# A change to a kernel

A Trainium2 kernel in Tile for eight cores. Each change is traced through the code before it is run; then its result is given, and at the end why.

## The inputs

From the reference program:

~~~python
D_MODEL = 2048
BATCH = 1
SEQ = 256
DEPTH = 1
CHUNK = 64
Q_BLOCK = 128
MIX_WIDTH = D_MODEL
EPS = 1e-6
MLA_HEADS = 8
MLA_Q_LORA = 512
MLA_KV_LORA = 256
MLA_NOPE = 128
MLA_ROPE = 64
MLA_V = 128
ROPE_BASE = 10000.0
SB_HEADS = 8
SB_DIM = 64
FOX_HEADS = 8
FOX_DIM = 64
IN_SIZES = (MLA_Q_LORA, MLA_KV_LORA, MLA_ROPE, 3 * SB_HEADS * SB_DIM, 3 * FOX_HEADS * FOX_DIM, FOX_HEADS)
IN_WIDTH = MLA_Q_LORA + MLA_KV_LORA + MLA_ROPE + 3 * SB_HEADS * SB_DIM + 3 * FOX_HEADS * FOX_DIM + FOX_HEADS
OUT_SIZES = (MLA_HEADS * MLA_V, SB_HEADS * SB_DIM, FOX_HEADS * FOX_DIM)
D_FF = 4 * D_MODEL
kernel_name = 'hybrid_mla_stickbreak_fox_block'
_drawn_inputs = setup_float32
def setup_float32(seed: int = 0) -> dict:
    key = jax.random.key(0)
    ks = jax.random.split(key, 20)
    n = jax.random.normal
    f32 = jnp.float32
    L, D = DEPTH, D_MODEL
    return {
        'x': n(ks[0], (BATCH, SEQ, D), f32),
        'c': n(ks[1], (BATCH, D), f32),
        'w_ada': n(ks[2], (L, D, 6 * D), f32) * (0.5 * D ** -0.5),
        'b_ada': n(ks[3], (L, 6 * D), f32) * 0.01,
        'norm_mix': 1.0 + 0.02 * n(ks[4], (L, D), f32),
        'w_in': n(ks[5], (L, D, IN_WIDTH), f32) * D ** -0.5,
        'q_norm': 1.0 + 0.02 * n(ks[6], (L, MLA_Q_LORA), f32),
        'w_uq': n(ks[7], (L, MLA_Q_LORA, MLA_HEADS * (MLA_NOPE + MLA_ROPE)), f32) * MLA_Q_LORA ** -0.5,
        'kv_norm': 1.0 + 0.02 * n(ks[8], (L, MLA_KV_LORA), f32),
        'w_ukv': n(ks[9], (L, MLA_KV_LORA, MLA_HEADS * (MLA_NOPE + MLA_V)), f32) * MLA_KV_LORA ** -0.5,
        'b_forget': 0.1 * n(ks[10], (L, FOX_HEADS), f32),
        'out_norm': 1.0 + 0.02 * n(ks[11], (L, MIX_WIDTH), f32),
        'w_out': n(ks[12], (L, MIX_WIDTH, D), f32) * MIX_WIDTH ** -0.5,
        'norm_ffn': 1.0 + 0.02 * n(ks[13], (L, D), f32),
        'w_ff1': n(ks[14], (L, D, D_FF), f32) * D ** -0.5,
        'w_ff2': n(ks[15], (L, D_FF, D), f32) * D_FF ** -0.5,
        'final_norm': 1.0 + 0.02 * n(ks[16], (D,), f32),
    }
def setup_float32(seed=0):
    import zlib
    import numpy as np
    out = dict(_drawn_inputs(seed))
    spreads = {}
    factors = {'b_ada': 2.997,
     'norm_mix': 8.0,
     'q_norm': 8.0,
     'kv_norm': 8.0,
     'b_forget': 8.0,
     'out_norm': 21.845,
     'norm_ffn': 16.76,
     'final_norm': 24.563}
    for name, (base, spread) in spreads.items():
        noise = np.random.default_rng([zlib.crc32(name.encode()), seed]).standard_normal(out[name].shape)
        drawn = base * np.exp(spread * noise) if base else spread * noise
        out[name] = __import__('jax').numpy.asarray(drawn.astype(out[name].dtype))
    for name, factor in factors.items():
        out[name] = (out[name] * factor).astype(out[name].dtype)
    return out
def setup_inputs():
    return {k: jnp.asarray(v).astype(jnp.bfloat16) for k, v in setup_float32(0).items()}
~~~

## The kernel

This version passes the check below.

~~~python
from contextlib import ExitStack
import numpy as np
import concourse.bass as bass
import concourse.tile as tile
from concourse import mybir
CORES = ("core_a", "core_b", "hbm")
BF = mybir.dt.bfloat16
F16 = mybir.dt.float16
F32 = mybir.dt.float32
ACT = mybir.ActivationFunctionType
OP = mybir.AluOpType
AX = mybir.AxisListType
ET = mybir.EngineType
EPS = 1e-6
NEG = -1e30
def input_shard_spec():
    return {
        "w_uq": (None, None, CORES),
        "w_ukv": (None, None, CORES),
        "w_out": (None, None, CORES),
        "norm_mix": (None, CORES),
        "norm_ffn": (None, CORES),
        "w_ff1": (None, None, CORES),
        "w_ff2": (None, CORES, None),
        "final_norm": (CORES,),
        "b_forget": (None, CORES),
    }
def rope_table():
    pos = np.arange(256, dtype=np.float32)
    inv = np.float32(10000.0) ** (-np.arange(0, 64, 2, dtype=np.float32) / np.float32(64))
    ang = pos[:, None] * inv[None, :].astype(np.float32)
    c, s = np.cos(ang).T, np.sin(ang).T
    return np.concatenate([c, c, s, s], axis=0).astype(np.float16)
def gate_rows():
    m = np.zeros((8, 128), np.float16)
    m[np.arange(8), 120 + np.arange(8)] = 1.0
    return m
def kernel(tc: tile.TileContext, ins: dict, outs: list) -> None:
    nc = tc.nc
    out = outs[0]
    V, S, G, T = nc.vector, nc.scalar, nc.gpsimd, nc.tensor
    table = nc.inline_tensor(rope_table())
    gates = nc.inline_tensor(gate_rows())
    def mm(o, lhsT, rhs, start, stop):
        return T.matmul(o, lhsT, rhs, start=start, stop=stop, skip_group_check=True)
    with ExitStack() as late:
        late.enter_context(tc.manual_schedule(engines={ET.SP, ET.PE, ET.Activation, ET.DVE, ET.Pool}))
        sp = late.enter_context(tc.sbuf_pool(name="sb", bufs=1))
        pp = late.enter_context(tc.psum_pool(name="ps", bufs=4))
        def sb(shape, dt, name):
            return sp.tile(shape, dt, name=name, tag=name)
        early = tc.sbuf_pool(name="early", bufs=1)
        ep = early.__enter__()
        def eb(shape, dt, name, tag=None, bufs=1):
            return ep.tile(shape, dt, name=name, tag=tag or name, bufs=bufs)
        def acc(name, shape=(128, 512), dt=F32):
            return pp.tile(list(shape), dt, name=name, tag="acc")
        def tmp(name, shape=(128, 512), dt=F32):
            return pp.tile(list(shape), dt, name=name, tag="tmp")
        S.preload_act_table_set("natural_log_exp_and_others")
        cb = sb([128, 16], BF, "cb")
        S.dma_start(out=cb[:], in_=ins["c"][0].rearrange("(p k) -> p k", k=16))
        wukv = sb([128, 2, 256], BF, "wukv")
        S.dma_start(out=wukv[:], in_=ins["w_ukv"][0].rearrange("(k p) n -> p k n", p=128))
        vr = sb([14, 128], BF, "vr")
        pid = nc.sync.partition_id()
        pid_v = nc.vector.partition_id()
        pid_g = nc.gpsimd.partition_id()
        chain = []
        def after(d, i):
            tc.add_manual_dep(d.ins, i.ins.name,
                              mybir.DependencyInfo(mybir.DependencyClass.Sync, mybir.DependencyReason.DATA),
                              reason="keeps the DMA queues free for an exchange")
        def ld(o, i, depth=4, hold=None):
            d = nc.sync.dma_start(out=o, in_=i)
            if len(chain) >= depth:
                after(d, chain[-depth])
            if hold is not None:
                after(d, hold)
            chain.append(d)
            return d
        xo = sb([128, 2, 256], BF, "xo")
        nc.sync.dma_start(out=xo[:], in_=ins["x"][0].rearrange("(t p) n -> p t n", p=128)[:, :, bass.ds(pid * 256, 256)])
        wada = ins["w_ada"][0].rearrange("(p k) n -> p k n", k=16)
        def ada_tile(blk):
            return eb([128, 16, 256], BF, f"wa{blk}", tag="wa", bufs=4)
        def ada_load(blk, k0=0, k1=16, step=4, **kw):
            for k in range(k0, k1, step):
                ld(wa[blk][:, k:min(k + step, k1), :], wada[:, k:min(k + step, k1), bass.ds(pid * 256 + blk * 2048, 256)], **kw)
        wa = {b: ada_tile(b) for b in (1, 0)}
        pid_s = nc.scalar.partition_id()
        bada = ins["b_ada"][0].rearrange("(b n) -> b n", b=6)
        for j in range(2):
            S.dma_start(out=vr[2 + 6 * j:8 + 6 * j, :], in_=bada[:, bass.ds(pid_s * 256 + j * 128, 128)])
        S.dma_start(out=vr[0:2, :], in_=ins["norm_mix"][0].rearrange("(k p) -> k p", p=128))
        for k0, k1 in ((0, 8), (8, 13), (13, 16)):
            for b in (1, 0):
                ada_load(b, k0, k1, k1 - k0, depth=99)
        win = ins["w_in"][0].rearrange("(r j p) n -> p j r n", p=128, j=2)
        wm = eb([128, 2, 8, 128], BF, "wm")
        for j in range(2):
            ld(wm[:, j, :, :], win[:, j, :, bass.ds(pid * 128 + ((pid + 1) >> 3) * 2888, 128)], depth=99)
        w3 = eb([128, 2, 8, 384], BF, "w3")
        wuq = sb([128, 4, 256], BF, "wuq")
        gsel = sb([128, 1], F16, "gsel")
        vr2 = sb([4, 128], BF, "vr2")
        gr = sb([8, 128], BF, "gr")
        V.memset(gr[:], 1.0)
        bfg = sb([128, 1], BF, "bfg")
        cs = sb([128, 256], F16, "cs")
        wo = sb([128, 16, 256], BF, "wo")
        w1 = sb([128, 8, 2, 1024], BF, "w1")
        w1src = ins["w_ff1"][0].rearrange("(r j p) n -> p r j n", p=128, j=2)
        w2a = sb([128, 8, 1024], BF, "w2a")
        w2src = ins["w_ff2"][0].rearrange("(k p) n -> p k n", p=128)
        def w2_load(dst, n):
            for k in (0, 2, 4, 6):
                ld(dst[:, k:k + 2, (n % 2) * 512:(n % 2) * 512 + 512], w2src[:, k:k + 2, n * 512:(n + 1) * 512])
        def w3_load(j, hold):
            for r0 in (0, 4):
                ld(w3[:, j, r0:r0 + 4, :], win[:, j, r0:r0 + 4, bass.ds(pid * 384 + 832, 384)], hold=hold)
                hold = None
        def loads_attention(hold):
            ld(wuq[:, :, 0:192], ins["w_uq"][0].rearrange("(k p) n -> p k n", p=128), hold=hold)
            nc.sync.dma_start(out=cs[:], in_=table[:, :])
            wa[2] = ada_tile(2)
            ada_load(2, 0, 12)
        def wo_load(b, hold=None):
            if b:
                ld(wo[b * 64 - 64:b * 64, 8:16, :],
                   ins["w_out"][0, 512 + b * 512:1024 + b * 512, :].rearrange("(r p) n -> p r n", p=64), hold=hold)
                return
            for r0 in (0, 4):
                ld(wo[:, r0:r0 + 4, :], ins["w_out"][0, r0 * 128:r0 * 128 + 512, :].rearrange("(r p) n -> p r n", p=128))
        def loads_rest(hold):
            ada_load(2, 12, 16, hold=hold)
            wa[4] = ada_tile(4)
            ada_load(4)
            wo_load(0)
            wo_load(1)
            wo_load(2)
            wa[3] = ada_tile(3)
            ada_load(3, 0, 4)
        def w1_load(j, rs, hold=None):
            for r in rs:
                ld(w1[:, r, j, :], w1src[:, r, j, :], hold=hold)
                hold = None
        def loads_ffn(hold):
            w1_load(0, range(2, 8), hold)
            w1_load(1, range(8))
            w2_load(w2a, 0)
            w2_load(w2a, 1)
        def select(t, pat, base, mul, op, f):
            G.affine_select(out=t, in_=t, pattern=pat, compare_op=op, fill=f, base=base, channel_multiplier=mul)
        def const(shape, dt, name, fill, sel=()):
            t = sb(shape, dt, name)
            G.memset(t[:], fill)
            for a in sel:
                select(t[:], *a)
            return t
        a2s = sb([128, 8, 128], F16, "a2s")
        V.memset(a2s[:], 0.0)
        eps = sb([128, 1], F32, "eps")
        V.memset(eps[:], EPS)
        one1 = sb([128, 1], F32, "one1")
        V.memset(one1[:], 1.0)
        ones = sb([128, 128], BF, "ones")
        V.memset(ones[:], 1.0)
        ident = const([128, 128], BF, "ident", 1.0, [([[-1, 128]], 0, 1, OP.is_equal, 0.0)])
        ident16 = sb([128, 128], F16, "ident16")
        V.tensor_copy(ident16[:], ident[:])
        filler = a2s[:].rearrange("p s n -> p (s n)")[:, 0:256]
        ssx_all = sb([128, 8, 2], F32, "ssx_all")
        h_all = [sb([128, 8, 256], F16, f"h_all{j}") for j in range(2)]
        pg = sb([128, 8, 256], F16, "pg")
        ssp_all = sb([128, 2, 256], BF, "ssp_all")
        a2r = sb([128, 8, 128], F16, "a2r")
        ob_all = sb([128, 8, 256], BF, "ob_all")
        oa_all = sb([128, 8, 256], BF, "oa_all")
        ss_all = sb([128, 2, 256], BF, "ss_all")
        rs_all = [sb([128, 8, 256], BF, f"rs_all{h}") for h in range(2)]
        ss3_all = [sb([128, 8, 3], F32, f"ss3_all{h}") for h in range(2)]
        yfin = [sb([128, 8, 258], BF, f"yfin{h}") for h in range(2)]
        y_all = [t[:, :, 0:257] for t in yfin]
        fin = [t[:, :, 0:256] for t in yfin]
        shm_all = sb([128, 8, 2], BF, "shm_all")
        shared = [shm_all, ssx_all, *h_all, pg, ssp_all, a2r, ob_all, oa_all, ss_all, *rs_all, *ss3_all, *yfin]
        G.memset(ssp_all[:], 0.0)
        G.memset(ss_all[:], 0.0)
        with tc.collective(replica_groups=[list(range(8))], sems=25, shared_outs=[t[:] for t in shared]) as cc:
            sems = list(cc.sems)
            def send(dst, src, repeat=None, rearrange=None):
                sem = sems.pop(0)
                inc = cc.remote_dma_broadcast_einops(dst, src, remote_sem=sem, repeat=repeat, rearrange=rearrange)
                cc.wait_inc(sem, inc, acquire=[dst])
            GATHER = "R p f -> S p R f"
            SCATTER = "R p S f -> S p R f"
            ssx = sb([128, 2], F32, "ssx")
            for t in range(2):
                xj = sb([128, 256], BF, f"xj{t}")
                V.scalar_tensor_tensor(out=xj[:], in0=xo[:, t, :], scalar=1.0, in1=xo[:, t, :], op0=OP.mult, op1=OP.mult,
                                       accum_out=ssx[:, t:t + 1])
            send(ssx_all[:], ssx[:], repeat=GATHER)
            nones = const([128, 128], BF, "nones", -1.0)
            mcaus = const([128, 128], BF, "mcaus", 0.0, [([[-1, 128]], 0, 1, OP.is_ge, NEG)])
            mchunk = const([128, 128], BF, "mchunk", 0.0)
            G.memset(mchunk[0:64, 64:128], NEG)
            mstrict = const([128, 128], BF, "mstrict", 0.0, [([[1, 128]], 0, -1, OP.is_gt, NEG)])
            nrev = const([128, 128], BF, "nrev", -1.0, [([[-1, 128]], 0, 1, OP.is_ge, 0.0)])
            ptri = sb([128, 256], F16, "ptri")
            G.memset(ptri[:], 1.0)
            select(ptri[:, 0:128], [[1, 128]], 0, -1, OP.is_ge, 0.0)
            ce = sb([128, 16], F32, "ce")
            S.activation(ce[:], cb[:], ACT.Exp, scale=-1.0)
            V.tensor_scalar_add(ce[:], ce[:], 1.0)
            V.reciprocal(ce[:], ce[:])
            ca = sb([128, 16], F16, "ca")
            V.tensor_mul(ca[:], ce[:], cb[:])
            mps = acc("mps")
            def mod_steps(k0, k1):
                for k in range(k0, k1):
                    for j in range(4):
                        mm(mps[:, j:j + 1], wa[1 - j // 2][:, k, (j % 2) * 128:(j % 2) * 128 + 128], ca[:, k:k + 1],
                           k == 0 and j == 0, k == 15)
            mod_steps(0, 8)
            rx = sb([128, 2], F32, "rx")
            V.reduce_sum(rx[:], ssx_all[:].rearrange("p r t -> p t r"), axis=AX.X)
            S.activation(rx[:], rx[:], ACT.Ln, scale=1.0 / 2048, bias=eps[:])
            S.activation(rx[:], rx[:], ACT.Exp, scale=-0.5)
            S.dma_start(out=gr[0:4, :], in_=ins["q_norm"][0].rearrange("(k p) -> k p", p=128))
            S.dma_start(out=gr[4:6, :], in_=ins["kv_norm"][0].rearrange("(k p) -> k p", p=128))
            S.dma_start(out=vr2[2:4, :], in_=ins["norm_ffn"][0].rearrange("(k p) -> k p", p=128))
            S.dma_start(out=bfg[:], in_=ins["b_forget"][:, :].to_broadcast([128, 1]))
            S.dma_start(out=gsel[:], in_=gates[bass.ds(pid_s, 1), :].rearrange("o p -> p o"))
            onorm = ins["out_norm"]
            S.dma_start(out=vr2[0:1, :], in_=onorm[:, bass.ds(pid_s * 128, 128)])
            S.dma_start(out=vr2[1:2, :].rearrange("o (a n) -> o a n", a=2),
                        in_=onorm[:, 1024:2048].rearrange("o (a n) -> o a n", a=2)[:, :, bass.ds(pid_s * 64, 64)])
            xs = sb([128, 2, 256], F16, "xs")
            for t in range(2):
                V.tensor_scalar(xs[:, t, :], xo[:, t, :], rx[:, t:t + 1], None, op0=OP.mult)
            xsp = tmp("xsp", (128, 1024), F16)
            for j in range(2):
                for t in range(2):
                    T.transpose(xsp[:, j * 256 + t * 128:j * 256 + (t + 1) * 128], xs[:, t, j * 128:(j + 1) * 128], ident16[:])
            xsT = sb([128, 2, 256], F16, "xsT")
            V.tensor_copy(xsT[:], xsp[:, 0:512].rearrange("p (j n) -> p j n", j=2))
            vtp = tmp("vtp", (128, 1024), BF)
            T.transpose(vtp[:, 0:14], vr[:], ident[0:14, 0:14])
            vc = sb([128, 14], F32, "vc")
            V.tensor_copy(vc[:], vtp[:, 0:14])
            def bcol(b):
                return vc[:, 2 + b:14:6]
            madd = sb([128, 4], F32, "madd")
            V.tensor_scalar(madd[:, 0:2], bcol(1), 1.0, None, op0=OP.add)
            V.tensor_copy(madd[:, 2:4], bcol(0))
            mmul = sb([128, 4], F32, "mmul")
            V.memset(mmul[:, 2:4], 1.0 / 64)
            V.tensor_scalar(mmul[:, 0:2], vc[:, 0:2], 1.0 / 64, None, op0=OP.mult)
            mod_steps(8, 16)
            modc = sb([128, 4], F32, "modc")
            V.tensor_add(modc[:], mps[:, 0:4], madd[:])
            V.tensor_mul(modc[:], modc[:], mmul[:])
            def h_of(j):
                ho = sb([128, 256], F16, f"ho{j}")
                op = V.tensor_scalar(ho[:], xsT[:, j, :], modc[:, j:j + 1], modc[:, 2 + j:3 + j], op0=OP.mult, op1=OP.add)
                send(h_all[j][:], ho[:], repeat=GATHER)
                return op
            w3_load(0, h_of(0))
            w3_load(1, None)
            xop = tmp("xop", (128, 1024), BF)
            for j in range(2):
                for t in range(2):
                    T.transpose(xop[:, j * 256 + t * 128:j * 256 + (t + 1) * 128], xo[:, t, j * 128:(j + 1) * 128], ident[:])
            xoT = sb([128, 2, 256], F32, "xoT")
            V.tensor_copy(xoT[:], xop[:, 0:512].rearrange("p (j n) -> p j n", j=2))
            h_of(1)
            rot = sb([128, 128], BF, "rot")
            G.memset(rot[:], 0.0)
            rh = rot[0:64, :]
            for a in [([[-1, 128]], 0, 1, OP.not_equal, 1.0),
                                                   ([[-1, 128]], 96, 1, OP.not_equal, 1.0)]:
                select(rh, *a)
            select(rot[0:64, 64:128], [[-1, 64]], -32, 1, OP.not_equal, -1.0)
            twice = const([128, 128], BF, "twice", 0.0)
            for base in (0, 64, -64):
                select(twice[:], [[-1, 128]], base, 1, OP.not_equal, 1.0)
            blk = const([128, 128], BF, "blk", 0.0)
            G.memset(blk[0:64, 0:64], 1.0)
            G.memset(blk[64:128, 64:128], 1.0)
            ones8 = const([128, 128], BF, "ones8", 0.0)
            G.memset(ones8[0:8, :], 1.0)
            fones = const([128, 128], BF, "fones", 1.0)
            G.memset(fones[:, 0:64], 0.0)
            epsb = const([128, 1], F32, "epsb", EPS)
            G.memset(epsb[64:128, :], 0.0)
            q3 = [sb([128, 256], F16, f"q3{i}") for i in range(2)]
            k3 = [sb([128, 256], F16, f"k3{i}") for i in range(2)]
            for t in (*q3, *k3):
                G.memset(t[64:128, :], 0.0)
            tsel = sb([128, 130], BF, "tsel")
            G.memset(tsel[:], 0.0)
            G.memset(tsel[0:4, 0:1], 0.5)
            G.memset(tsel[0:6, 1:130], 1.0)
            G.memset(tsel[0:4, 1:130], 0.0)
            vb = const([128, 4, 128], BF, "vb", 0.0)
            warm = tmp("warm")
            for i in range(15):
                mm(warm[:, 0:256], ident16[:], filler, i == 0, i == 14)
            KS = [(j, r) for j in range(2) for r in range(8)]
            pm = acc("pm")
            p3 = [acc(f"p3{i}") for i in range(3)]
            p3.append(tmp("p3b"))
            def pm_step(k):
                j, r = KS[k]
                mm(pm[:, 0:256], wm[:, j, r, :], h_all[j][:, r, :], k == 0, k == 15)
            def p3_step(k, i):
                j, r = KS[k]
                if i < 2:
                    mm(p3[i][:, 0:256], w3[:, j, r, i * 128:(i + 1) * 128], h_all[j][:, r, :], k == 0, k == 15)
                    return
                for t in range(2):
                    mm(p3[2 + t][:, 0:128], w3[:, j, r, 256:384], h_all[j][:, r, t * 128:(t + 1) * 128], k == 0, k == 15)
            for k in range(8):
                pm_step(k)
            vtg = tmp("vtg", (128, 1024), BF)
            T.transpose(vtg[:, 0:8], gr[:], ident[0:8, 0:8])
            gc = sb([128, 8], F32, "gc")
            V.tensor_copy(gc[:], vtg[:, 0:8])
            gown = sb([128, 1], F32, "gown")
            V.tensor_copy(gown[:], gc[:, bass.ds(pid_v, 1)])
            nbf = sb([128, 1], F32, "nbf")
            V.tensor_scalar(nbf[:], bfg[:], -1.0, None, op0=OP.mult)
            for k in range(4):
                for i in range(3):
                    p3_step(k, i)
            for k in range(8, 16):
                pm_step(k)
            pmb = sb([128, 256], F16, "pmb")
            last = V.tensor_scalar(pmb[:], pm[:, 0:256], gown[:], None, op0=OP.mult)
            send(pg[:], pmb[:], repeat=GATHER)
            loads_attention(last)
            sqp = sb([128, 256], BF, "sqp")
            S.square(sqp[:], pm[:, 0:256])
            for k in (4, 5, 6, 7, 8, 9):
                if k == 6:
                    sst = tmp("sst")
                    mm(sst[:, 0:256], ones[:], sqp[:], True, True)
                    sso = sb([1, 2, 256], BF, "sso")
                    S.copy(sso[:, 0, :], sst[0:1, 0:256])
                    V.tensor_sub(sso[:, 1, :], sst[0:1, 0:256], sso[:, 0, :])
                    send(ssp_all[0:8], sso[:], repeat="R p a f -> S (R p) a f")
                for i in range(3):
                    p3_step(k, i)
            vtp2 = tmp("vtp2", (128, 1024), BF)
            T.transpose(vtp2[:, 0:4], vr2[:], ident[0:4, 0:4])
            vc2 = sb([128, 4], F32, "vc2")
            V.tensor_copy(vc2[:], vtp2[:, 0:4])
            for i in range(3):
                for k in range(10, 16):
                    p3_step(k, i)
            G.tensor_scalar(wuq[:, :, 192:224], wuq[:, :, 160:192], -1.0, None, op0=OP.mult)
            G.tensor_copy(wuq[:, :, 224:256], wuq[:, :, 128:160])
            puts = []
            def put(eng, pid_e, i, half, t):
                src = p3[i][:, t * 128:(t + 1) * 128] if i < 2 else p3[2 + t][:, 0:128]
                rows = slice(64 * t, 64 * t + 64)
                dst = a2s[rows, bass.ds((pid_e * 6 + 2 * i + half) & 7, 1), :]
                op = (V.tensor_copy if eng is V else S.copy)(dst, src[64 * half:64 * half + 64, :].unsqueeze(1))
                for o, e, u in puts:
                    if e is not eng and u == t:
                        tc.declare_no_dep(op.ins, o.ins, reason="different slots")
                puts.append((op, eng, t))
                return op
            for t in range(2):
                for half in range(2):
                    put(V, pid_v, 0, half, t)
                    put(S, pid_s, 1, half, t)
            for half in range(2):
                put(V, pid_v, 2, half, 0)
                s2 = put(S, pid_s, 2, half, 1)
            last = s2
            send(a2r[:], a2s[:], rearrange=SCATTER)
            loads_rest(last)
            TILES = ((0, 128), (128, 256))
            st = tmp("st")
            gt = acc("gt")
            rp = tmp("rp")
            kps = acc("kps")
            qps = acc("qps")
            vps = acc("vps")
            z = tmp("z")
            fs = tmp("fs")
            for t in range(2):
                mm(gt[:, t:t + 1], pg[:, 7, t * 128:(t + 1) * 128], gsel[:], t == 0, True)
            mm(gt[:, 256:512], rot[:], pg[:, 6, :], False, True)
            for a in range(2):
                mm(st[:, 256:512], tsel[:, 2:130], ssp_all[:, a, :], a == 0, a == 1)
            for k in range(4):
                mm(rp[:, 0:256], wuq[:, k, 128:256], pg[:, k, :], k == 0, k == 3)
            rkb = sb([128, 256], F32, "rkb")
            S.activation(rkb[:], st[:, 256:512], ACT.Ln, scale=4096.0 / 256, bias=eps[:])
            S.activation(rkb[:], rkb[:], ACT.Exp, scale=-0.5)
            rk = sb([128, 256], F16, "rk")
            V.tensor_mul(rk[:], gt[:, 256:512], cs[:])
            fx = sb([128, 2], F32, "fx")
            V.tensor_scalar(fx[:], gt[:, 0:2], -64.0, nbf[:], op0=OP.mult, op1=OP.add)
            for k in range(4):
                mm(qps[:, 0:256], wuq[:, k, 0:128], pg[:, k, :], k == 0, k == 3)
            for k in range(2):
                mm(kps[:, 0:256], wukv[:, k, 0:128], pg[:, 4 + k, :], k == 0, k == 1)
            mm(st[:, 0:256], twice[:], rk[:], False, True)
            rq = sb([128, 256], F16, "rq")
            V.tensor_mul(rq[:], rp[:, 0:256], cs[:])
            fa = sb([128, 2], F32, "fa")
            S.activation(fa[:], fx[:], ACT.Abs)
            S.activation(fa[:], fa[:], ACT.Exp, scale=-1.0)
            qnT = sb([128, 256], F16, "qnT")
            S.copy(qnT[:], qps[:, 0:256])
            S.activation(fa[:], fa[:], ACT.Ln, bias=one1[:])
            rkk = sb([128, 256], F16, "rkk")
            S.copy(rkk[:], st[:, 0:256])
            for t in range(2):
                for a in range(2):
                    mm(gt[:, 8 + 2 * t:10 + 2 * t], ssp_all[:, a, t * 128:(t + 1) * 128], tsel[:, 0:2], False, a == 1)
            knT = sb([128, 256], F16, "knT")
            V.tensor_mul(knT[:], kps[:, 0:256], rkb[:])
            rc = sb([128, 4], F32, "rc")
            S.activation(rc[:], gt[:, 8:12], ACT.Ln, scale=4096.0 / 256, bias=eps[:])
            S.activation(rc[:], rc[:], ACT.Exp, scale=-0.5)
            ms_ = tmp("msc")
            for t, (lo, n) in enumerate(TILES):
                mm(ms_[:, lo + n - 128:lo + n], ident[:], mchunk[:], t == 0, False)
            for t in range(2):
                mm(z[:, 256 * t:256 * t + 128], ident[:], mstrict[:], t == 0, False)
            for t, (lo, n) in enumerate(TILES):
                qs = slice(t * 128, (t + 1) * 128)
                mm(ms_[:, lo:lo + n], rq[:, qs], rkk[:, 0:n], False, False)
                mm(ms_[:, lo:lo + n], qnT[:, qs], knT[:, 0:n], False, True)
            def got(t, p, rows=slice(0, 128)):
                e = ((p + 2) >> 3, (p >> 2) + 1, (((p + 6) >> 3) & 1) + 2)[t % 3]
                return a2r[rows, bass.ds(e + 4 * (t // 3), 1), :].squeeze(1)
            v3 = [sb([128, 128], F16, f"v3{i}") for i in range(2)]
            def kq(i, eng, p, parts=((0, 0), (0, 1), (1, 0), (1, 1))):
                for a, h in parts:
                    dst, t, c = ((k3, 3 * i + 1, 32.0), (q3, 3 * i, 16.0))[a]
                    eng.tensor_scalar(dst[i][0:64, h * 128:(h + 1) * 128], got(t, p, slice(64 * h, 64 * h + 64)), c, None,
                                      op0=OP.mult)
            lf = sb([128, 2], F32, "lf")
            V.scalar_tensor_tensor(out=lf[:], in0=fx[:], scalar=0.0, in1=fa[:], op0=OP.max, op1=OP.add)
            kq(0, V, pid_v, ((0, 0), (0, 1)))
            lfh = sb([128, 2, 2], F16, "lfh")
            V.tensor_copy(lfh[:, 0, :], lf[:])
            kq(0, V, pid_v, ((1, 0), (1, 1)))
            V.tensor_sub(lfh[:, 1, :], lf[:], lfh[:, 0, :])
            kq(1, G, pid_g)
            mm(z[:, 0:256], k3[0][:, 0:128], q3[0][:], False, False)
            mm(z[:, 256:384], k3[0][:, 128:256], q3[0][:, 128:256], False, False)
            for t, (lo, n) in enumerate(TILES):
                mm(fs[:, lo + n - 128:lo + n], ident[:], mcaus[:], t == 0, False)
            for i in range(2):
                f0, f1 = (lfh[:, i, t:t + 1].to_broadcast([128, 128]) for t in range(2))
                mm(fs[:, 0:128], f0, ptri[:, 0:128], False, False)
                mm(fs[:, 128:384], f0, ptri[:], False, False)
                mm(fs[:, 256:384], f1, ptri[:, 0:128], False, False)
            for t in range(2):
                for k in range(2):
                    mm(vps[:, t * 128:(t + 1) * 128], pg[:, 4 + k, t * 128:(t + 1) * 128], wukv[:, k, 128:256], k == 0 and t == 0, k == 1)
            qsc = sb([128, 2], F32, "qsc")
            V.tensor_scalar(qsc[:], rc[:, 0:4:2], float(4096 * 192.0 ** -0.5), None, op0=OP.mult)
            for i in range(2):
                G.tensor_copy(v3[i][:], got(3 * i + 2, pid_g))
            def sm_max(sc, scale, name):
                mx = sb([128, 2], F32, name + "mx")
                for t, (lo, n) in enumerate(TILES):
                    V.reduce_max(mx[:, t:t + 1], sc[:, lo:lo + n], axis=AX.X)
                if scale is None:
                    V.tensor_scalar(mx[:], mx[:], -1.0, None, op0=OP.mult)
                else:
                    V.scalar_tensor_tensor(out=mx[:], in0=mx[:], scalar=-1.0, in1=scale[:], op0=OP.mult, op1=OP.mult)
                return mx
            def sm_exp(sc, mx, scale, name):
                pb = sb([128, 384], BF, name + "pb")
                for t, (lo, n) in enumerate(TILES):
                    S.activation(pb[:, lo:lo + n], sc[:, lo:lo + n], ACT.Exp, bias=mx[:, t:t + 1],
                                 scale=1.0 if scale is None else scale[:, t:t + 1])
                return pb
            pts = tmp("pts", (128, 1024), BF)
            def sm_t(pb, lo, name):
                for i in range(3):
                    T.transpose(pts[:, lo + i * 128:lo + (i + 1) * 128], pb[:, i * 128:(i + 1) * 128], ident[:])
                pT = sb([128, 384], BF, name + "pT")
                V.tensor_copy(pT[:], pts[:, lo:lo + 384])
                return pT
            last_op = [None]
            def weigh(o, v, w, first, final):
                mm(o[:, 0:256], v(0), w[:, 0:256], first, False)
                mm(o[:, 128:256], v(1), w[:, 256:384], False, final)
            def head_sq(o, l, name):
                so = sb([128, 256], BF, name + "so")
                l2 = sb([128, 256], BF, name + "l2")
                if name == "m":
                    S.square(so[:], o[:, 0:256])
                S.activation(l2[:], l[:, 0:256], ACT.Square, scale=EPS ** 0.5)
                if name == "b":
                    S.square(so[:], o[:, 0:256])
                return so, l2
            def head_stat(o, so, l2, onesm):
                mm(o[:, 256:512], onesm[:], l2[:], False, False)
                mm(o[:, 256:512], onesm[:], so[:], False, True)
            def head_rsqrt(o, n, name, **kw):
                rn = sb([128, 256], F32, name + "rn")
                S.activation(rn[:], o[:, 256:512], ACT.Ln, scale=1.0 / n, **kw)
                return rn
            def head_norm(o, rn, gcol, name):
                S.activation(rn[:], rn[:], ACT.Exp, scale=-0.5)
                oT = sb([128, 256], BF, name + "oT")
                last_op[0] = V.scalar_tensor_tensor(out=oT[:], in0=o[:, 0:256], scalar=gcol, in1=rn[:], op0=OP.mult, op1=OP.mult)
                return oT
            mmx = sm_max(ms_, qsc, "m")
            vsc = sb([128, 4], F32, "vsc")
            V.tensor_scalar(vsc[:], rc[:], 64.0, None, op0=OP.mult)
            ze = sb([128, 384], F32, "ze")
            S.activation(ze[:], z[:, 0:384], ACT.Abs)
            mpb = sm_exp(ms_, mmx, qsc, "m")
            S.activation(ze[:], ze[:], ACT.Exp, scale=-1.0)
            S.activation(ze[:], ze[:], ACT.Ln, bias=one1[:])
            for t, (lo, n) in enumerate(TILES):
                mm(fs[:, lo:lo + n], q3[1][:, t * 128:(t + 1) * 128], k3[1][:, 0:n], False, True)
            vtok = acc("vtok", (128, 8, 64))
            for i in range(2):
                mm(vtok[:, 2 * i:2 * i + 2, :].rearrange("p t f -> p (t f)"), v3[i][:], ident16[:], i == 0, True)
            vm = sb([128, 2, 128], BF, "vm")
            for t in range(2):
                V.tensor_scalar(vm[:, t, :], vps[:, t * 128:(t + 1) * 128], vsc[:, 2 * t + 1:2 * t + 2], None, op0=OP.mult)
            fpb = sb([128, 384], BF, "fpb")
            def fpb_put(t):
                lo, n = TILES[t]
                S.activation(fpb[:, lo:lo + n], fs[:, lo:lo + n], ACT.Exp, bias=fmx[:, t:t + 1])
            mp2 = acc("mp2")
            def mod_cols(lo, w, mp2=mp2, k0=0, k1=16):
                for i in range(2):
                    for k in range(k0, k1):
                        mm(mp2[:, lo + i:lo + i + 1], w[:, k, i * 128:i * 128 + 128], ca[:, k:k + 1], False, k == 15)
            def busy(n, mp2=mp2, start=False):
                for i in range(n):
                    mm(mp2[:, 256:512], ident16[:], filler, start and i == 0, True)
            busy(1, start=True)
            mpT = sm_t(mpb, 0, "m")
            fmx = sm_max(fs, None, "f")
            def vb_put(i):
                V.tensor_scalar(vb[:, 2 * i:2 * i + 2, i * 64:i * 64 + 64], vtok[:, 2 * i:2 * i + 2, :], 64.0, None, op0=OP.mult)
            vb_put(0)
            spb = sb([128, 384], BF, "spb")
            V.scalar_tensor_tensor(out=spb[:], in0=z[:, 0:384], scalar=0.0, in1=ze[:], op0=OP.max, op1=OP.add)
            vb_put(1)
            busy(2)
            oa = acc("oa")
            ob = acc("ob")
            fsums = acc("fsums")
            busy(2)
            weigh(oa, lambda t: vm[:, t, :], mpT, True, True)
            weigh(ms_, lambda t: ones[:], mpT, True, True)
            sq_a = head_sq(oa, ms_, "m")
            fpb_put(0)
            fpb_put(1)
            mod_cols(2, wa[4], k1=8)
            head_stat(oa, *sq_a, ones)
            mm(z[:, 0:384], nrev[:], spb[:], False, False)
            mm(z[:, 128:256], nones[:], spb[:, 256:384], False, True)
            fpT = sm_t(fpb, 384, "f")
            rn_m = head_rsqrt(oa, 128, "m")
            ab = sb([128, 384], BF, "ab")
            S.activation(ab[:], z[:, 0:384], ACT.Exp)
            oaT = head_norm(oa, rn_m, vc2[:, 0:1], "m")
            send(oa_all[:], oaT[:], repeat=GATHER)
            ada_load(3, 4, 9, 5, hold=last_op[0])
            mod_cols(0, wa[2])
            weigh(fsums, lambda t: fones[:], fpT, True, True)
            weigh(ob, lambda t: vb[:, 2 + t, :], fpT, True, False)
            weigh(ob, lambda t: vb[:, t, :], ab, False, True)
            sq_b = head_sq(ob, fsums, "b")
            mod_cols(2, wa[4], k0=8)
            head_stat(ob, *sq_b, blk)
            ga = sb([128, 2], F32, "ga")
            V.tensor_add(ga[:], mp2[:, 0:2], bcol(2))
            am = sb([128, 2], F32, "am")
            V.scalar_tensor_tensor(out=am[:], in0=mp2[:, 2:4], scalar=1.0, in1=bcol(4), op0=OP.add, op1=OP.add)
            V.tensor_mul(am[:], am[:], vc2[:, 2:4])
            gaa = sb([128, 2], F32, "gaa")
            V.tensor_mul(gaa[:], ga[:], am[:])
            xoa = sb([128, 2, 256], F32, "xoa")
            for j in range(2):
                V.tensor_scalar(xoa[:, j, :], xoT[:, j, :], am[:, j:j + 1], None, op0=OP.mult)
            obT = head_norm(ob, head_rsqrt(ob, 64, "b", bias=epsb[:]), vc2[:, 1:2], "b")
            send(ob_all[:], obT[:], repeat=GATHER)
            ada_load(3, 9, 16, 4, hold=last_op[0])
            w1_load(0, range(1))
            for n in (0, 512):
                ld(w1[:, 1, 0, n:n + 512], w1src[:, 1, 0, n:n + 512])
            mp4 = tmp("mp4")
            busy(8, mp4, True)
            yj = [sb([128, 256], BF, f"yj{j}") for j in range(2)]
            shm = sb([128, 2], BF, "shm")
            xp = [acc(f"xp{j}") for j in range(2)]
            for j in range(2):
                for r in range(8):
                    mm(xp[j][:, 0:256], wo[:, r, j * 128:(j + 1) * 128], oa_all[:, r, :], r == 0, False)
            x2T = sb([128, 2, 256], F32, "x2T")
            sq2 = sb([128, 2, 256], BF, "sq2")
            x2h = sb([128, 2, 2, 256], BF, "x2h")
            x2 = sb([128, 2, 256], F32, "x2")
            def xp_b(j, rs):
                for r in rs:
                    mm(xp[j][:, 0:256], wo[:, 8 + r, j * 128:(j + 1) * 128], ob_all[:, r, :], False, r == 7)
            def y_of(j, lo=0, hi=256):
                V.scalar_tensor_tensor(out=yj[j][:, lo:hi], in0=xp[j][:, lo:hi], scalar=gaa[:, j:j + 1],
                                       in1=xoa[:, j, lo:hi], op0=OP.mult, op1=OP.add)
                if j == 0:
                    send(y_all[j][:, :, lo:hi], yj[j][:, lo:hi], repeat=GATHER)
            def x2_of(j):
                V.scalar_tensor_tensor(out=x2T[:, j, :], in0=xp[j][:, 0:256], scalar=ga[:, j:j + 1], in1=xoT[:, j, :],
                                       op0=OP.mult, op1=OP.add)
                S.copy(x2h[:, 0, j, :], x2T[:, j, :])
                S.square(sq2[:, j, :], x2T[:, j, :])
            def x2_low(j):
                V.tensor_sub(x2h[:, 1, j, :], x2T[:, j, :], x2h[:, 0, j, :])
            xp_b(0, range(8))
            y_of(0, 0, 128)
            x2_of(0)
            V.scalar_tensor_tensor(out=yj[0][:, 128:256], in0=xp[0][:, 128:256], scalar=gaa[:, 0:1],
                                   in1=xoa[:, 0, 128:256], op0=OP.mult, op1=OP.add)
            mod_cols(0, wa[3], mp4, 0, 12)
            xp_b(1, range(3))
            mod_cols(0, wa[3], mp4, 12, 16)
            loads_ffn(V.tensor_add(shm[:], mp4[:, 0:2], bcol(3)))
            x2_low(0)
            send(shm_all[:], shm[:], repeat=GATHER)
            send(y_all[0][:, :, 128:256], yj[0][:, 128:256], repeat=GATHER)
            for i in range(2):
                G.tensor_copy(y_all[i][:, :, 256:257], shm_all[:, :, i:i + 1])
            xp_b(1, range(3, 8))
            y_of(1)
            up = [(acc if f < 4 else tmp)(f"up{f}") for f in range(8)]
            def x2_back(j, ts=(0, 1)):
                for t in ts:
                    u = up[5 - 3 * j + t][:, 257:385] if len(ts) == 2 or t == 0 else acc("x2p")[:, 0:128]
                    for a in range(2):
                        mm(u, x2h[:, a, j, t * 128:(t + 1) * 128], ident[:], a == 0 and j <= t, a == 1)
                    S.copy(x2[:, t, j * 128:(j + 1) * 128], u)
            x2_back(0)
            x2_of(1)
            x2_low(1)
            early.__exit__(None, None, None)
            lp = late.enter_context(tc.sbuf_pool(name="late", bufs=1, reuse_waits="tile"))
            cur = [16448 + 8192]
            def lb(shape, dt, name, off=None):
                if off is None:
                    off = cur[0]
                    cur[0] += (int(np.prod(shape[1:])) * (4 if dt == F32 else 2) + 63) // 64 * 64
                return lp.tile(shape, dt, name=name, tag=name, offset=off)
            w2b = lb([128, 8, 1024], BF, "w2b", 0)
            wa[5] = lb([128, 16, 256], BF, "wa5", 16448)
            w2_load(w2b, 2)
            w2_load(w2b, 3)
            fnb = lb([128, 256], BF, "fnb")
            ld(fnb[:], ins["final_norm"][:].unsqueeze(0).to_broadcast([128, 256]))
            ada_load(5, 0, 8)
            ada_load(5, 8, 16)
            x3 = [lb([128, 256], F32, f"x3{h}") for h in range(2)]
            yf = [lb([128, 256], BF, f"yf{h}") for h in range(2)]
            j3 = [lb([128, 256], BF, f"j3{h}") for h in range(2)]
            uT = lb([128, 8, 256], BF, "uT")
            part = [lb([128, 8, 256], BF, f"part{h}") for h in range(2)]
            def ff1(j, rs, fs_):
                for r in rs:
                    for f in fs_:
                        mm(up[f][:, 0:257], w1[:, r, j, f * 128:(f + 1) * 128], y_all[j][:, r, :], j + r == 0, (j, r) == (1, 7))
            F = range(8)
            FIRST = (((0,), (0, 1, 2, 4, 7)), ((1,), (0, 1, 2)), ((0,), (5, 6, 3)), ((1,), (3, 4, 7, 5, 6)))
            for lo, hi in ((0, 128), (128, 257)):
                for rs, fs_ in FIRST:
                    for r in rs:
                        for f in fs_:
                            mm(up[f][:, lo:hi], w1[:, r, 0, f * 128:(f + 1) * 128], y_all[0][:, r, lo:hi],
                               r + lo == 0 and f not in (5, 6), False)
            ssr = sb([1, 2, 256], BF, "ssr")
            for t in range(2):
                cols = slice(t * 128, (t + 1) * 128)
                for j in range(2):
                    mm(up[t][:, 257:385], ones[:], sq2[:, j, cols], False, j == 1)
                V.tensor_copy(ssr[:, 0, cols], up[t][0:1, 257:385])
                V.tensor_sub(ssr[:, 1, cols], up[t][0:1, 257:385], ssr[:, 0, cols])
            send(ss_all[0:8], ssr[:], repeat="R p a f -> S (R p) a f")
            send(y_all[1][:, :, 0:256], yj[1][:], repeat=GATHER)
            x2_back(1, (0,))
            ff1(0, range(2, 4), (4, 5, 6, 7, 2, 3))
            ff1(0, range(2, 4), (0, 1))
            ff1(0, range(4, 8), F)
            rfb = sb([128, 2, 128], F32, "rfb")
            for i in range(2):
                for a in range(2):
                    mm(up[4 + 3 * i][:, 257:385], ones8[:], ss_all[:, a, i * 128:(i + 1) * 128], False, a == 1)
            for i in range(2):
                S.activation(rfb[:, i, :], up[4 + 3 * i][:, 257:385], ACT.Ln, scale=1.0 / 2048, bias=eps[:])
            S.activation(rfb[:], rfb[:], ACT.Exp, scale=-0.5)
            rfb = rfb[:].rearrange("p i n -> p (i n)")
            ff1(1, range(4), F)
            bf = sb([128, 8], F32, "bf")
            uts = {}
            uts_ = [lb([128, 256], F32, f"ut{i}") for i in range(8)]
            def square(f):
                u = uts[f][:]
                if f in (0, 2, 4):
                    G.tensor_mul(uT[:, f, :], u, u)
                elif f in (3, 6):
                    S.square(uT[:, f, :], u)
                else:
                    V.tensor_mul(uT[:, f, :], u, u)
            for f in range(8):
                if f == 0:
                    ff1(1, range(4, 7), (1, 0))
                ff1(1, range(4 if f > 1 else 7, 8), [f])
                ut = uts_[f % 4]
                V.tensor_mul(ut[:], up[f][:, 0:256], rfb)
                V.tensor_copy(bf[:, f:f + 1], up[f][:, 256:257])
                uts[f] = uts_[4 + f % 4]
                if f == 4:
                    square(3)
                S.activation(uts[f][:], ut[:], ACT.Relu, bias=bf[:, f:f + 1])
                if f > 1 and f != 5:
                    square(f - 2)
            square(6)
            square(7)
            gmb = uts_[0]
            def ff2_rows(*ns, between=None):
                fps = {n: acc(f"fp0{n}") for n in ns}
                for ks in (range(6), range(6, 8)):
                    if between and 6 in ks:
                        between()
                    for n in ns:
                        w, c = (w2a, w2b)[n // 2], (n % 2) * 512
                        for k in ks:
                            mm(fps[n][:], uT[:, k, 0:128], w[:, k, c:c + 512], k == 0, k == 7)
                for n in ns:
                    src = fps[n][:].rearrange("p (s n) -> p s n", s=2)
                    if n == 3:
                        V.tensor_copy(part[0][:, 6:8, :], src)
                        continue
                    V.tensor_copy(part[0][:, 2 * n:2 * n + 1, :], src[:, 0:1, :])
                    S.copy(part[0][:, 2 * n + 1:2 * n + 2, :], src[:, 1:2, :])
            PIECES = (slice(0, 64), slice(64, 128), slice(128, 208), slice(208, 256))
            def ff2_cols(q, halves=(0, 1), between={}):
                cols = PIECES[q]
                for half in halves:
                    fp = (acc, tmp)[half](f"fp1{q}{half}", (128, 4, 128))
                    fp = fp[:, 0:4, 0:cols.stop - cols.start]
                    for k in range(8):
                        if (half, k) in between:
                            between[half, k]()
                        mm(fp, uT[:, k, 128:256], (w2a, w2b)[half][:, k, :].rearrange("p (d n) -> p d n", d=4)[:, :, cols],
                           k == 0, k == 7)
                    (S.copy if half or q > 1 else V.tensor_copy)(part[1][:, 4 * half:4 * half + 4, cols], fp)
            ss3 = [sb([128, 3], F32, f"ss3{h}") for h in range(2)]
            V.memset(ss3[0][:, 1:3], 0.0)
            def finish_x(h, rd, cols, i):
                V.tensor_mul(x3[h][:, cols], rd, gmb[:, cols])
                V.tensor_add(x3[h][:, cols], x3[h][:, cols], x2[:, h, cols])
                if i == 2:
                    V.scalar_tensor_tensor(out=j3[h][:, cols], in0=x3[h][:, cols], scalar=1.0, in1=x3[h][:, cols], op0=OP.mult,
                                           op1=OP.mult, accum_out=ss3[h][:, i:i + 1])
                else:
                    S.activation(j3[h][:, cols], x3[h][:, cols], ACT.Square, accum_out=ss3[h][:, i:i + 1])
                V.tensor_mul(yf[h][:, cols], x3[h][:, cols], fnb[:, cols])
            def s3_of(h):
                s3 = sb([128, 1], F32, f"s3{h}")
                V.reduce_sum(s3[:], ss3_all[h][:], axis=AX.XY)
                S.activation(s3[:], s3[:], ACT.Ln, scale=1.0 / 2048, bias=eps[:])
                S.activation(s3[:], s3[:], ACT.Exp, scale=-0.5)
                return s3[:]
            def scale_out(h, r0, r1, s3, q, eng=V):
                if eng is S:
                    S.mul(part[h][:, r0:r1, :], fin[h][:, r0:r1, :], s3)
                else:
                    V.tensor_scalar(part[h][:, r0:r1, :], fin[h][:, r0:r1, :], s3, None, op0=OP.mult)
                q.dma_start(out=out[0, h * 128:(h + 1) * 128, r0 * 256:r1 * 256],
                            in_=part[h][:, r0:r1, :].rearrange("p r n -> p (r n)"))
            ff2_rows(0, 1)
            ff2_cols(0, (0,))
            ff2_rows(2)
            ff2_rows(3, between=lambda: ff2_cols(1, (0,)))
            for lo in (0, 128):
                send(rs_all[0][:, :, lo:lo + 128], part[0][:, :, lo:lo + 128], rearrange=SCATTER)
            ff2_cols(0, (1,))
            gmp = acc("gmp")
            gmc = sb([128, 2], F16, "gmc")
            def gm_cols():
                for i in range(2):
                    for k in range(16):
                        mm(gmp[:, i:i + 1], wa[5][:, k, i * 128:i * 128 + 128], ca[:, k:k + 1], i + k == 0, k == 15)
                for i in range(2):
                    S.activation(gmc[:, i:i + 1], gmp[:, i:i + 1], ACT.Identity, bias=vc[:, 7 + 6 * i:8 + 6 * i])
            def gm_row():
                for i in range(2):
                    mm(gmp[:, 256 + i * 128:384 + i * 128], gmc[:, i:i + 1].to_broadcast([128, 128]), ident16[:], False, True)
                S.copy(gmb[:], gmp[:, 256:512])
            ff2_cols(1, (1,), between={(1, 7): gm_cols})
            rd0 = uts_[5]
            for lo, hi in ((0, 64), (128, 256)):
                V.reduce_sum(rd0[:, lo:hi], rs_all[0][:, :, lo:hi].rearrange("p r f -> p f r"), axis=AX.X)
            t4 = uts_[1][:].rearrange("p (r f) -> p r f", r=4)
            t2 = uts_[2][:, 0:128].rearrange("p (r f) -> p r f", r=2)
            G.tensor_add(t4, rs_all[0][:, 0:4, 64:128], rs_all[0][:, 4:8, 64:128])
            G.tensor_add(t2, t4[:, 0:2, :], t4[:, 2:4, :])
            G.tensor_add(rd0[:, 64:128], t2[:, 0, :], t2[:, 1, :])
            send(rs_all[1][:, :, 0:128], part[1][:, :, 0:128], rearrange=SCATTER)
            def first_half():
                finish_x(0, rd0[:], slice(0, 256), 0)
                send(fin[0][:, :, 0:160], yf[0][:, 0:160], repeat=GATHER)
            ff2_cols(2, between={(0, 3): gm_row, (1, 0): first_half})
            send(rs_all[1][:, :, 128:208], part[1][:, :, 128:208], rearrange=SCATTER)
            send(ss3_all[0][:], ss3[0][:], repeat=GATHER)
            send(fin[0][:, :, 160:256], yf[0][:, 160:256], repeat=GATHER)
            rd1 = uts_[6]
            V.reduce_sum(rd1[:, 0:128], rs_all[1][:, :, 0:128].rearrange("p r f -> p f r"), axis=AX.X)
            ff2_cols(3)
            x2_back(1, (1,))
            send(rs_all[1][:, :, 208:256], part[1][:, :, 208:256], rearrange=SCATTER)
            finish_x(1, rd1[:, 0:128], slice(0, 128), 0)
            send(fin[1][:, :, 0:128], yf[1][:, 0:128], repeat=GATHER)
            def finish_last(i, cols):
                rd = (acc, tmp, acc)[i](f"rd1{i}")
                for r in range(8):
                    mm(rd[:, cols], ident[:], rs_all[1][:, r, cols], r == 0, r == 7)
                finish_x(1, rd[:, cols], cols, i)
            s30 = s3_of(0)
            finish_last(1, slice(128, 208))
            scale_out(0, 0, 2, s30, nc.sync, S)
            send(fin[1][:, :, 128:208], yf[1][:, 128:208], repeat=GATHER)
            finish_last(2, slice(208, 256))
            send(ss3_all[1][:], ss3[1][:], repeat=GATHER)
            send(fin[1][:, :, 208:256], yf[1][:, 208:256], repeat=GATHER)
            for r0, r1, eng in ((4, 6, V), (6, 8, V), (2, 4, S)):
                scale_out(0, r0, r1, s30, nc.sync, eng)
            s31 = s3_of(1)
            here = sb([128, 4], BF, "here")
            V.tensor_copy(here[:], fin[1][:, 7, 0:256:64])
            for i, (r0, r1) in enumerate(((0, 2), (2, 4), (4, 6), (6, 8))):
                scale_out(1, r0, r1, s31, S if i % 2 else nc.sync)
~~~

## The check

Each version is built for the chip and then run in the instruction-level simulator with its race detector on. The run must end, and the outputs must be finite and agree with the reference within bounds. A version can fail by a data race, a semaphore race, a deadlock, NaN or inf, wrong values, a read of memory that it has not written, or a refusal by the build. The simulator fills memory that was never written with NaN and refuses most reads of bytes that still belong to an earlier tile. Tile gives a tile its slot at its first write; tiles of one tag take their slots in the order in which the code first writes them, while other ready work may be reordered; a deadlock over slots is found when the kernel is built.

## Change 1, to the kernel above

~~~diff
--- before.py
+++ after.py
@@ -185,8 +185,6 @@
         fin = [t[:, :, 0:256] for t in yfin]
         shm_all = sb([128, 8, 2], BF, "shm_all")
         shared = [shm_all, ssx_all, *h_all, pg, ssp_all, a2r, ob_all, oa_all, ss_all, *rs_all, *ss3_all, *yfin]
-        G.memset(ssp_all[:], 0.0)
-        G.memset(ss_all[:], 0.0)
         with tc.collective(replica_groups=[list(range(8))], sems=25, shared_outs=[t[:] for t in shared]) as cc:
             sems = list(cc.sems)
             def send(dst, src, repeat=None, rearrange=None):
@@ -290,6 +288,8 @@
             G.memset(blk[64:128, 64:128], 1.0)
             ones8 = const([128, 128], BF, "ones8", 0.0)
             G.memset(ones8[0:8, :], 1.0)
+            G.memset(ssp_all[:], 0.0)
+            G.memset(ss_all[:], 0.0)
             fones = const([128, 128], BF, "fones", 1.0)
             G.memset(fones[:, 0:64], 0.0)
             epsb = const([128, 1], F32, "epsb", EPS)
~~~

### Trace

1. Hunk 1 deletes `G.memset(ssp_all[:], 0.0)` and `G.memset(ss_all[:], 0.0)`, which stood just before `with tc.collective(...)`. Hunk 2 adds the same two lines inside the collective, after `G.memset(ones8[0:8, :], 1.0)` and before `fones`. Touched: two [128, 2, 256] BF buffers, both in `shared`, and the Pool queue. No tag, bank, shape or semaphore count changes: `sems=25` and the `send` list are as before.

2. Legality and coverage. A Pool memset of an SBUF bf16 tile touches no PSUM, and both handles exist since before the collective. Local readers are `mm(st[:, 256:512], tsel[:, 2:130], ssp_all[:, a, :], ...)`, the `gt[:, 8 + 2 * t:...]` matmuls, and `mm(up[4 + 3 * i]..., ones8[:], ss_all[:, a, ...])`. All are written later than the new memsets, so rows 8 to 127 are still zero by program order and Tile's tracked dependencies. Never-written bytes: closed.

3. Who else writes these bytes? `send(ssp_all[0:8], sso[:], repeat="R p a f -> S (R p) a f")` makes each of eight cores R write row R of `ssp_all` on every core S. `send(ss_all[0:8], ssr[:], ...)` does likewise. The memset covers rows 0 to 127, so rows 0 to 7 have a local writer and eight senders. The final bytes must be the senders'.

4. The old order. The memsets preceded the collective, which names these buffers in `shared_outs`. Its entry is the printed place where a core hands shared buffers over to peers. The new memsets fall after that entry, so an order must come from the exchanges themselves.

5. Does local Tile tracking order the memset against a peer's write? `cc.wait_inc(sem, inc, acquire=[dst])` follows the send. On the receiver it orders later local reads after arrival. It does not hold a peer's write back until an earlier local Pool memset finishes. The peer issues on its own `sso`. An order therefore needs a chain from core S's memset to core R's `ssp` send.

6. Trace that chain backwards for `ssp_all`, R=3 writing to S=0. The send needs `sso`, from `sst`, from `sqp`, from `pm`. `pm_step(k)` for k=0..15 reads `wm` and `h_all[j][:, r, :]`; at k=0 that is j=0, r=0, and at k=8 it is j=1, r=0, both from core 0. So core 3 needs core 0's `ho0` and `ho1`.

7. Does core 0 produce `ho1` only after its memset? `h_of(1)` is a Vector `tensor_scalar` on `xsT` and `modc`, and its send is written before `rot`, `twice`, `blk`, `ones8` and the new memsets. Its inputs rest on earlier Pool work (`ident`), not on anything at or after the new lines. Even if a send is issued from Pool, this one comes earlier in that queue than the memset.

8. Could another exchange close it? The sends before `ssp` are `ssx`, `ho0`, `ho1` and `pg`. `pg` on core 0 is written after the memset, but core 3's `pm`, `sqp` and `sso` do not read `pg` data. Core 3's `ones` comes from its own Vector. No wait in the path depends on core 0's moved memset. The Trainium skill's overview states that engines are independent and synchronise only through semaphores, so a typical gap in time is no order. The suspicion stands: rows 0 to 7 of `ssp_all` have two unordered writers.

9. Same question for `ss_all`. Its senders need `sq2`, from `xp`, which uses `ob_all` from every core. `ob` on core 0 depends on `q3`/`k3`, whose Pool memsets of rows 64 to 127 come after the new `ss_all` memset, and on `kq(1, G, pid_g)`. A chain through Pool therefore exists, subject to Pool completion across its cores: the Trainium skill's GPSIMD page says consecutive Pool instructions are not a barrier between the eight cores, but completion of a later one needs all eight, each working in order. This one is much the safer of the two.

10. Weighing. No cycle is added, since no new wait points forward. In the likely timing the memset runs well before the row arrives, so values may come out right; if it came late, it would erase sums of squares. The fault independent of timing is the unordered pair on `ssp_all[0:8]`, local memset against remote row writes, which a race detector should report. The forecast is a data race.

Verdict before the run: it fails with a data race (chance of passing: 13 in 100).

### Result

The version failed with a data race.

~~~text
concourse.bass_interp.WorkerRaceCondition: Worker process crashed during simulation: 1 (exit code 1), 2 (exit code 1), 3 (exit code 1), 4 (exit code 1), 5 (exit code 1), 6 (exit code 1), 7 (exit code 1), 8 (exit code 1)
Worker 1 raised bass_rust.RaceCondition: Multi-core race on ssp_all_165: prior op issued by core 0, current op issued by core 5 (detected on core 0)
WRITE(ssp_all_165) without proper synchronization with prior op WRITE(ssp_all_165) which is core 0 Pool instruction #32, but this WRITE is only synchronized with core 0 Pool instructions through #17.
Prior Instruction I-361 :  PL Memset out=[dt.bfloat16@ssp_all_165_set:[[512, 128], [1, 512]]] mode=Const constant=0  layer=timed_kernel
Current Instruction I-470 :  PL RemoteDMABroadcastHostgenTriggerAnt wait:S[DVE_88]>=30 out=[dt.bfloat16@ssp_all_165_set:[[512, 8], [1, 512]]] in=[dt.bfloat16@sso_467_set:[[512, 1], [1, 512]]] contiguous_bytes=1024 remote_sem=105 remote_sem_name=collective_4_88 local_sem_update=SyncUpdate(sync_type='semaphore', id=139, ant_name='DMAHOSTGEN1_88', update_mode='sem-add-imm', update_value=16, update_reg=None) src_stride_d=0 src_stride_i=0 src_stride_j=0 dst_stride_s=262144 dst_stride_i=0 dst_stride_j=0 dim_i=1 dim_j=1 dst_shared=False cce=0 cce_dtype=0 replica_group_size=8 port_peer_only=False  lay [cut]
Prior Instruction Traceback:
File "kernel.py", line 291, in kernel
G.memset(ssp_all[:], 0.0)
Current Instruction Traceback:
File "kernel.py", line 352, in kernel
send(ssp_all[0:8], sso[:], repeat="R p a f -> S (R p) a f")
File "kernel.py", line 192, in send
inc = cc.remote_dma_broadcast_einops(dst, src, remote_sem=sem, repeat=repeat, rearrange=rearrange)
~~~

## Trying a fix

Steps 6 to 8 found it: core 0's `G.memset(ssp_all[:], 0.0)` is Pool #32, while core 5's `ssp_all` write is synchronised with core 0's Pool only through #17. The memset must precede a hand-over that every sender has passed; collective entry provides one, so only this moved line goes back.

~~~diff
--- before.py
+++ after.py
@@ -186,4 +186,5 @@
         shm_all = sb([128, 8, 2], BF, "shm_all")
         shared = [shm_all, ssx_all, *h_all, pg, ssp_all, a2r, ob_all, oa_all, ss_all, *rs_all, *ss3_all, *yfin]
+        G.memset(ssp_all[:], 0.0)
         with tc.collective(replica_groups=[list(range(8))], sems=25, shared_outs=[t[:] for t in shared]) as cc:
             sems = list(cc.sems)
@@ -289,5 +290,4 @@
             ones8 = const([128, 128], BF, "ones8", 0.0)
             G.memset(ones8[0:8, :], 1.0)
-            G.memset(ssp_all[:], 0.0)
             G.memset(ss_all[:], 0.0)
             fones = const([128, 128], BF, "fones", 1.0)
~~~

The `ssp_all` memset regains the order of the passing kernel. The risk is `ss_all`, still cleared inside the collective, whose race the first message could have hidden. Each core's `ss_all` memset precedes the `q3` and `k3` memsets that its `ob` waits for, and every `ssr` needs `ob_all` from all cores through `xp` and `sq2`, so that chain should order it. Space and semaphore counts stay as they were. A pass is likely. Chance of passing: 91 in 100.

The patched version passed the check.

The run confirms that the race on `ssp_all` is gone and that the late `ss_all` memset passes; it was not run on a chip. For the check the patch cures the fault, and it gives up the `ssp_all` half of the change. "collective entry provides one" is not shown: the `h_all` sends, later on the same queue, can carry the order too. By the code, a place inside the collective before those sends would serve, if a chain of waits leads from the memset to one of them.

## Why change 1 failed

A remote write needs a chain from the local write of the same bytes; the rule comes from the message. `cc.wait_inc` makes this core's later accesses of the acquired buffer wait, and holds no peer's push back.

In the first kernel both memsets stood before `with tc.collective`, hence ahead of core 0's `ho0` and `ho1` sends on the Pool queue. Each peer's `pm_step` reads those rows before its `ssp_all` push, so the existing exchange could carry the order. The patch restores that for `ssp_all`.

For the check, that missing order is the whole fault: no run showed an erased row.

On a chip. By the code and the pages nothing orders this pair on a chip either: if the memset came late, it would erase sums of squares (not run).

The trace in hindsight. The forecast of a data race was right. Steps 6 and 7 decided it, and step 8 rightly rules out `pg`.

Step 4 guessed in calling the collective's entry the place of the hand-over. The patched version puts the `ssp_all` memset before both that entry and the `h_all` sends, so its pass cannot tell which of them orders it; by the code the sends suffice. Step 10's remark that the memset likely runs early was not tested by any run.

Step 9's doubt on `ss_all` is settled for the check: the patched version keeps that memset in its late place, and passes.

To carry over. When a local clear of a buffer that peers push into is moved, trace each peer's push back to the sends it needs from the clearing core, and check that at least one of them comes after the clear through a chain of waits.
